# A change to a kernel

A Trainium2 kernel in raw Bass. Each change is traced through the code before it is run; then its result is given, and at the end why.

## The inputs

From the reference program:

~~~python
D_MODEL = 1024
BATCH = 1
SEQ = 256
DEPTH = 2
RET_HEADS = 4
RET_QK_DIM = 128
RET_V_DIM = 256
MLSTM_HEADS = 4
MLSTM_QK_DIM = 128
MLSTM_V_DIM = 256
CONV_WIDTH = 4
CHUNK = 128
D_FF = -(-8 * D_MODEL // (3 * 256)) * 256
ROPE_BASE = 10000.0
NORM_EPS = 1e-5
DEEPNORM_ALPHA = (2 * DEPTH) ** 0.25
DEEPNORM_BETA = (8 * DEPTH) ** -0.25
RET_QK = RET_HEADS * RET_QK_DIM
RET_V = RET_HEADS * RET_V_DIM
ML_QK = MLSTM_HEADS * MLSTM_QK_DIM
ML_V = MLSTM_HEADS * MLSTM_V_DIM
IN_SIZES = (RET_QK, RET_QK, RET_V, RET_V, 2 * ML_QK, ML_V, ML_V, MLSTM_HEADS, MLSTM_HEADS, D_MODEL, D_MODEL)
IN_BETA = (1.0, 1.0, DEEPNORM_BETA, 1.0, 1.0, DEEPNORM_BETA, 1.0, 1.0, 1.0, 1.0, 1.0)
IN_OFFSETS = tuple(int(o) for o in np.cumsum(IN_SIZES)[:-1])
D_IN = int(sum(IN_SIZES))
HEAD_DIM = 64
D_MIX = D_MODEL
N_HEADS_TOTAL = D_MIX // HEAD_DIM
N_HEADS_DIL = N_HEADS_TOTAL // 2
N_LRU_BLOCKS = N_HEADS_TOTAL // 4
N_HEADS_SB = N_HEADS_TOTAL // 4
W_DIL = N_HEADS_DIL * HEAD_DIM
def setup_inputs(seed=0):
    out = dict(first_inputs(seed))
    for name, value in second_inputs(seed + 1).items():
        if name != "x":
            out[name + "_2"] = value
    return out
def setup_inputs(seed=0):
    import zlib
    import numpy as np
    out = dict(_drawn_inputs(seed))
    spreads = {}
    factors = {'b_merge': 8.0,
     'conv_b': 8.0,
     'ret_norm_g': 8.0,
     'mlstm_norm_g': 8.0,
     'norm_gain_2': 4.582,
     'conv_b_2': 3.469,
     'gate_a_b_2': 33.561,
     'gate_x_b_2': 22.343}
    for name, (base, spread) in spreads.items():
        noise = np.random.default_rng([zlib.crc32(name.encode()), seed]).standard_normal(out[name].shape)
        drawn = base * np.exp(spread * noise) if base else spread * noise
        out[name] = __import__('jax').numpy.asarray(drawn.astype(out[name].dtype))
    for name, factor in factors.items():
        out[name] = (out[name] * factor).astype(out[name].dtype)
    return out
~~~

## The kernel

This version passes the check below. Parts that the changes do not touch are left out, as marked.

~~~python
from contextlib import ExitStack
import numpy as np
import concourse.bass as bass
from concourse import mybir
F32 = mybir.dt.float32
F32R = mybir.dt.float32r
ALU = mybir.AluOpType
ACT = mybir.ActivationFunctionType
AX = mybir.AxisListType
P = 128
S = 256
D = 1024
DEPTH = 2
# ... lines 14 to 19 left out
RMS_EPS = 1e-6
NEG = -1.0e30
KU = 4
# ... lines 23 to 34 left out
PAR = {}
# ... lines 36 to 77 left out
def units_of(A):
    out = []
    def cols(w, c0, n, skew=0):
# ... lines 81 to 83 left out
        while k0 < ks:
            nk = ks % KU if ks % KU and k0 == ks - 3 * KU - ks % KU else KU
# ... lines 86 to 109 left out
    for l in range(DEPTH):
# ... lines 111 to 118 left out
B1 = ("mv0", "mv1", "gate", "mqk0", "mqk1", "rv0", "rv1", "rq", "rk", "ga0", "ga1", "gb0", "gb1", "rg0", "rg1", "mo0", "mo1",
      "yr0", "yr1", "ym0", "ym1", "out0", "out1", "ff0", "ff1", "ff2", "ff3", "ff4", "ff5", "ff6", "ff7", "ff8", "ff9", "ff10",
      "dn0", "dn1")
B2 = ("q", "k", "av", "ag", "cqk", "b", "cvg", "o0", "o1")
AUX1 = ("gt", "gm", "gb", "d0", "d1", "d2", "d3", "s0", "s1", "v00", "v01", "s2", "v10", "v11", "s3", "v20", "v21", "v30", "v31",
        "tq0", "tq1", "tk0", "tk1", "rs0", "rs1", "rp0", "rs2", "rp1", "rs3", "rp2", "rp3",
        "or0", "or1", "or2", "or3", "om0", "om1", "om2", "om3", "xa00", "xa01", "xa10", "xa11", "f00", "f01", "f10", "f11",
# ... lines 126 to 132 stand in the diff
    "rv0": (("conv 1 1", "d 0", "d 1"), ("conv 1 2", "d 2"), ("conv 1 3", "d 3"), ("silu",)),
    "rv1": ((), ("s 0",), ("s 1", "v 0 0"), ("v 0 1",)),
    "rq": (("s 2", "v 1 0"), ("v 1 1",), ("s 3", "v 2 0"), ("v 2 1",)),
    "rk": (("v 3 0",), ("v 3 1",), ("hm1", "tq 0"), ("tq 1", "hm2")),
    "ga0": ((), (), ("tk 0",), ("tk 1",)),
# ... lines 138 to 143 left out
SIDE2 = {
# ... lines 145 to 149 left out
    "o0": (("cg", "l3"), ("sp 0", "l4")),
    "o1": (("sp 1", "l5"), ()),
}
YPOS = {0: 0, 1: 1, 2: 2, 3: 3, 6: 4, 7: 5, 4: 6, 5: 7}
def tables(units):
    at, end, half, n, h, u = {}, {}, {}, 0, 0, 0
    for l in range(DEPTH):
        for name in B1:
            at[name, l], n = n, n + 1
            u += 1 if name == "gate" else 5 if (name, l) == ("mv0", 0) else 6 if name in ("dn0", "dn1") else 2
            end[name, l] = u
            if name in ("out1", "ff0", "ff1", "dn1") or (l == 1 and name in ("mv0", "mv1")):
                h += 1
                half[name, l] = h
    for l in range(DEPTH):
        for name in B2:
            at[name, l], n = n, n + 1
            u += 2
            end[name, l] = u - 1 + (name == "o1") if name in ("o0", "o1") else u
            if name == "o0":
                end[name, l] = u + 1
            if name == "o1":
                end[name, l] = u
            if name in ("q", "k", "o0", "o1"):
                h += 1
                half[name, l] = h
    assert u == len(units)
    aux, n = {}, 0
    for l in range(DEPTH):
        for name in AUX1:
# ... lines 180 to 186 stand in the diff
    units = units_of(A)
    NU = len(units)
    AT, END, HALF, AUX = tables(units)
    raw_at, cum = [16] * HEAD, [0] * RAW
    for u in range(HEAD, NU):
# ... lines 192 to 194 left out
    with top:
        def sb(name, shape, dt=F32, ctx=top):
            return ctx.enter_context(nc.sbuf_tensor(name, shape, dt))
        def sem(name):
            return top.enter_context(nc.semaphore(name))
        cst = sb("cst", [P, NCST])
        par = sb("par", [P, DEPTH, NPAR])
# ... lines 202 to 206 left out
        X = sb("X", [P, 2, D])
        xh = sb("xh", [P, 8, S], F32R)
        xl = sb("xl", [P, 8, S], F32R)
        rows2 = sb("rows2", [P, D])
# ... lines 211 to 243 left out
        with ExitStack() as areas:
            a4 = lambda n, s, d=F32: sb(n, s, d, areas)
            yh, yl = a4("yh", [P, 8, S], F32R), a4("yl", [P, 8, S], F32R)
# ... lines 247 to 251 left out
            xc = a4("xc", [P, 2, S])
# ... lines 253 to 258 left out
            ee = sb("ee", [P, H, 384], F32, areas)
        ps = [top.enter_context(nc.psum_tensor(f"ps{i}", [P, 512], F32)) for i in range(8)]
        s_raw = [sem(f"s_raw{i}") for i in range(RAW)]
        s_first = [sem(f"s_first{u}") for u in range(HEAD)]
        s_hi, s_lo, s_used, s_half = sem("s_hi"), sem("s_lo"), sem("s_used"), sem("s_half")
# ... lines 264 to 271 stand in the diff
        s_vec, s_act = sem("s_vec"), sem("s_act")
        s_abs, s_exp, s_logf, s_gcol, s_gbias = sem("s_abs"), sem("s_exp"), sem("s_logf"), sem("s_gcol"), sem("s_gbias")
        s_dec, s_conv, s_mqk, s_vstat, s_mvar, s_mstd = (
            sem("s_dec"), sem("s_conv"), sem("s_mqk"), sem("s_vstat"), sem("s_mvar"), sem("s_mstd"))
        s_rot, s_rstat, s_rvar, s_rsd, s_gated, s_sph = (
            sem("s_rot"), sem("s_rstat"), sem("s_rvar"), sem("s_rsd"), sem("s_gated"), sem("s_sph"))
        s_mixed, s_mixh, s_mix, s_gate, s_ffm, s_hidh, s_hid, s_hbias = (
            sem("s_mixed"), sem("s_mixh"), sem("s_mix"), sem("s_gate"), sem("s_ffm"), sem("s_hidh"), sem("s_hid"), sem("s_hbias"))
        s_rope, s_den, s_prob, s_silu, s_yraw, s_yh, s_y = (
            sem("s_rope"), sem("s_den"), sem("s_prob"), sem("s_silu"), sem("s_yraw"), sem("s_yh"), sem("s_y"))
        s_ln, s_tail, s_stick, s_conv2, s_lra, s_lre, s_lrv, s_lrs = (
            sem("s_ln"), sem("s_tail"), sem("s_stick"), sem("s_conv2"), sem("s_lra"), sem("s_lre"), sem("s_lrv"), sem("s_lrs"))
        def C(name, a=0, b=None, rows_=P):
            o, n = CST[name]
            return cst[0:rows_, o + a:o + (n if b is None else b)]
        def R(name, l, a=0, b=None, rows_=P):
            o, n = PAR[name]
# ... lines 289 to 294 stand in the diff
        def main(name, l):
            g = AT[name, l]
            return ps[2 * (g % 2)], ps[2 * (g % 2) + 1]
        def freed(name, l, t):
            g = AT[name, l]
            gates = sum(g > AT["gate", i] for i in range(DEPTH)) if g % 2 == AT["gate", 0] % 2 and t == 1 else 0
            return s_free[2 * (g % 2) + t], g // 2 - gates
        def done(name, l, t=1):
            return (s_half, HALF[name, l]) if t == 0 and (name, l) in HALF else (s_used, END[name, l])
        def aux(name, l):
            i = AUX[name, l]
            return ps[4 + i % 4], s_fill[i % 4], s_drain[i % 4], i // 4
        xT = hml[:, :, :].rearrange("p t c -> p (t c)").rearrange("p (k c) -> p k c", k=8)
        xTsrc = A["xT"].rearrange("(k p) c -> p k c", p=P)
        st6 = small[:, 0:24].rearrange("p (t c s) -> p t c s", t=2, c=2)
        mv2 = small[:, 24:28].rearrange("p (t s) -> p t s", t=2)
        rsd = small[:, 28:30]
# ... lines 312 to 327 left out
        xn = lambda t: sg2[:, 4 * t:4 * t + 4, :].rearrange("p k t -> p (k t)")
# ... lines 329 to 331 left out
        def weights(r, u):
            nk, n = units[u][:2]
# ... lines 334 to 347 left out
        def sync(sp):
            for u in range(NU):
                nk, n, parts, _ = units[u]
                dst = source(u)[:, 0:nk * n].rearrange("p (k c) -> p k c", k=nk)
                if u >= HEAD + RAW:
                    sp.wait_ge(s_lo, 2 * (u - RAW + 1))
                if u in (0, 2, 3):
                    q = max(u - 1, 0)
                    k0, n_ = FIRST[q]
                    sp.dma_start(xT[:, k0:k0 + n_, :], xTsrc[:, k0:k0 + n_, :]).then_inc(s_xT[q], 16)
                for src, c0, w in parts:
                    sp.dma_start(dst[:, :, c0:c0 + w], src).then_inc(landed(u), 16)
                if u == 5:
                    sp.dma_start(par[:, :, :], A["par"].rearrange("l p n -> p l n")).then_inc(s_par, 16)
                if u == 7:
                    sp.dma_start(cst[:, :], A["cst"]).then_inc(s_cst, 16)
                if u == 18:
# ... lines 365 to 371 stand in the diff
            def power(o, in_, n, before, v, after):
                pool.wait_ge(before, v)
                pool.tensor_tensor(o, in_, C("mhalf", 0, n), ALU.pow).then_inc(after, 1)
            def layer_rows(g, b, l):
                pool.dma_start(rows[:, 0, :], A[g][l:l + 1, :].partition_broadcast(P)).then_inc(s_row, 16)
                pool.dma_start(rows[:, 1, :], A[b][l:l + 1, :].partition_broadcast(P)).then_inc(s_row, 16)
            pool.memset(gb[:, 0, :], 1.0).then_inc(s_warm, 1)
            pool.wait_ge(s_cst, 16)
            pool.dma_start(gw[:, :, :], A["gw"][0:4].rearrange("n p c -> p n c")).then_inc(s_gw, 16)
            for l in range(DEPTH):
# ... lines 382 to 385 left out
                for t in range(2):
                    power(rsd[:, t:t + 1], rsd[:, t:t + 1], 1, s_var, 4 * l + t + 1, s_rstd)
                pool.wait_ge(s_xn, 8 * l + 4)
                layer_rows("ln2_g", "ln2_b", l)
                if l == DEPTH - 1:
                    pool.dma_start(rows2[:, :], A["norm_gain"][0:1, :].partition_broadcast(P)).then_inc(s_row2, 16)
                for t in range(2):
                    power(rsd[:, t:t + 1], rsd[:, t:t + 1], 1, s_var, 4 * l + 2 + t + 1, s_rstd)
                    if l == DEPTH - 1:
                        power(rsd[:, t:t + 1], rsd[:, t:t + 1], 1, s_ms, t + 1, s_rms)
            for l in range(DEPTH):
                pool.wait_ge(s_rm, 4 * l + 4)
                gain = A["norm_gain"][l + 1:l + 2, :] if l < DEPTH - 1 else A["final_gain"][0:1, :]
                pool.dma_start(rows2[:, :], gain.partition_broadcast(P)).then_inc(s_row2, 16)
                if l == 1:
                    _, _, drained, n = aux("2l1", 0)
                    pool.wait_ge(drained, n + 1)
                    pool.dma_start(gw[:, :, :], A["gw"][4:8].rearrange("n p c -> p n c")).then_inc(s_gw, 16)
                for t in range(2):
                    power(rsd[:, t:t + 1], rsd[:, t:t + 1], 1, s_ms, 2 * l + 2 + t + 1, s_rms)
        def tensor(pe):
# ... lines 407 to 418 left out
            def open_bank(name, l, t):
                free, v = freed(name, l, t)
                if v > 0:
                    pe.wait_ge(free, v)
                return main(name, l)[t]
            def open_aux(name, l):
                bank, fill, drained, n = aux(name, l)
                if n > 0:
                    pe.wait_ge(drained, n)
                return bank, fill
            def aux_done(name, l):
                _, _, drained, n = aux(name, l)
                pe.wait_ge(drained, n + 1)
            def main_done(name, l, t):
                free, v = freed(name, l, t)
                pe.wait_ge(free, v + 1)
# ... lines 435 to 437 left out
            def x_whole(v):
                def ready(k):
# ... lines 440 to 447 left out
            def x_part(v):
                def ready(k, t):
# ... lines 450 to 452 left out
            def tok3(o, lh, ll, k, t, h_, l_, start):
                mm(o, lh[:, k, tok_half(t)], h_, start)
                mm(o, lh[:, k, tok_half(t)], l_, False)
                return mm(o, ll[:, k, tok_half(t)], h_, False)
# ... lines 457 to 460 left out
            def group(plan, steps, name, l, nu, lh, ll, ready, mode):
                banks = [open_bank(name, l, t) for t in range(2)]
                k, slot = 0, 0
                for i in range(nu):
                    u, nk, h_, l_ = take()
# ... lines 466 to 482 left out
            def half_k(t, bank, lh, ll, ready, k, unit, last, mid=None, mid_at=2):
                u, nk, h_, l_ = unit
# ... lines 485 to 495 left out
            def by_half(name, l, head, tail, lh, ll, ready, mid, mid_at=3):
                k = 0
                for i in range(head):
                    unit = take()
                    for t in range(2):
                        bank = open_bank(name, l, t) if i == 0 else main(name, l)[t]
                        half_k(t, bank, lh, ll, ready, k, unit, False)
                    k += unit[1]
                last = [take() for _ in range(tail)]
                for t in range(2):
                    bank = main(name, l)[t] if head else open_bank(name, l, t)
                    kt = k
                    for unit in last:
                        end = unit is last[-1]
                        half_k(t, bank, lh, ll, ready, kt, unit, end, mid if t == 1 and end else None, mid_at)
                        kt += unit[1]
            def pair(a, b, l, ready, after, third, fifth):
# ... lines 513 to 520 left out
                last = take()
# ... lines 522 to 533 left out
            def gate(l):
                bank = open_bank("gate", l, 0)
                u, nk, h_, l_ = take()
# ... lines 537 to 617 left out
            def gated_ready(tag, l):
                def ready(k):
# ... lines 620 to 622 left out
            def mix_ready(l):
                def ready(k, t=0):
# ... lines 625 to 627 left out
            def hidden_ready(l):
                def ready(k, t=0):
# ... lines 630 to 749 left out
            def lru_gates(l):
# ... lines 751 to 753 left out
                pe.wait_ge(s_gw, 16 * (l + 1))
# ... lines 755 to 761 left out
            def values_and_gates(l):
                bv, bg = open_bank("cvg", l, 0), open_bank("cvg", l, 1)
                for n in range(2):
                    u, nk, h_, l_ = take()
                    pe.wait_ge(s_lo, 2 * u + 2)
                    for kk in range(nk):
                        k = KU * n + kk
                        for t in range(2):
                            tok3(bv[:, 256 * t:256 * t + 256], xh, xl, k, t, h_[:, kk, 0:256], l_[:, kk, 0:256], k == 0 and t == 0)
                        for j in range(2):
                            cs = slice(256 + P * j, 384 + P * j)
                            r = col3(bg[:, S * j:S * j + S], xh, xl, k, h_[:, kk, cs], l_[:, kk, cs], k == 0 and j == 0)
                        if kk == nk - 1:
                            r.then_inc(s_used, 1)
# ... lines 776 to 779 left out
            def project(l, turn_first):
                for c in range(2):
                    name = f"o{c}"
                    bank = [open_bank(name, l, t) for t in range(2)]
                    u, nk, h_, l_ = take()
                    pe.wait_ge(s_lo, 2 * u + 2)
                    for k in range(4):
# ... lines 787 to 799 stand in the diff
                            if t == 0 and k0 == 4:
                                pe.wait_ge(s_lo, 2 * u + 2)
                            for k in (k0, k0 + 1):
                                if t == 0 and c == 0:
                                    y_ready(l, k)
                                r = tok3(main(f"o{c}", l)[t][:, :], yh, yl, k, t, h_[:, k - 4, :], l_[:, k - 4, :], False)
                            if k0 == 6:
                                r.then_inc(s_half if t == 0 else s_used, 1)
                                if t == 1 and c == 0:
                                    turn_first()
            for l in range(DEPTH):
                tag, at = ("xb", 1) if l == 0 else ("2x", 0)
                one = lambda name, mode: group(SIDE2, steps2, name, l, 2, xh, xl, x_whole(4 + l), mode)
                pair("q", "k", l, x_part(4 + l), lambda: turn_x(at, tag, 1, 4 * l, xn(1), s_rm), nothing, nothing)
# ... lines 814 to 818 left out
                project(l, nothing if l == DEPTH - 1 else lambda: turn_x(0, "2x", 0, 4, xn(0), s_rm))
            assert use == NU
        def scalar(act):
# ... lines 822 to 827 left out
            def highs(upto):
                nonlocal high
                while high < min(upto, NU):
# ... lines 831 to 833 left out
                    if u >= RING:
                        act.wait_ge(s_used, u - RING + 1)
                    if units[u][1] == 8:
                        hi, _, src = gate_columns_of(u)
                        act.activation(hi, src, ACT.Copy).then_inc(s_hi, 1)
                    else:
                        act.activation(stretch(wh, u, 0, m), source(u)[:, 0:m], ACT.Copy).then_inc(s_hi, 1)
# ... lines 841 to 844 left out
            def own(r):
                nonlocal count
                count += 1
                r.then_inc(s_act, 1)
                act.wait_ge(s_act, count)
            def main_full(name, l, t=1):
                act.wait_ge(*done(name, l, t))
# ... lines 852 to 865 left out
            def split_x(tag, l, t, v):
                for q in range(2):
                    bank, fill, drained, n = aux(f"{tag}{t}{q}", l)
                    act.wait_ge(fill, n + 1)
                    act.activation(xh[:, 4 * q:4 * q + 4, tok_half(t)], bank[:, :].rearrange("p (k t) -> p k t", k=4), ACT.Copy).then_inc(s_xh, 1)
# ... lines 871 to 874 left out
            def copy_mv(l, t, c):
                main_full(f"mv{c}", l, t)
                act.activation(mv[:, t, 2 * c:2 * c + 2, 0:256], main(f"mv{c}", l)[t][:, :].rearrange("p (h d) -> p h d", h=2),
                               ACT.Copy).then_inc(freed_by(f"mv{c}", l, t), 1)
# ... lines 879 to 881 left out
            def floor_of_max(l):
                act.wait_ge(s_gbias, l + 1)
                bank, _, drained, _ = aux("gb", l)
                act.activation(gcol[:, 1, :, :], bank[:, 0:8].rearrange("p (t h) -> p t h", t=2), ACT.Exp).then_inc(drained, 1)
            def decay(l, h):
                _, _, drained, n = aux(f"d{h}", l)
                act.wait_ge(drained, n + 1)
                act.activation(dd_of(h), dd_of(h), ACT.Exp).then_inc(s_dec, 1)
            def conv_bias(l, i, j):
                if j == 0:
                    name, o0 = f"mqk{i}", PAR["convw"][0] + 16 * i
# ... lines 893 to 898 left out
            def silu_qk(l):
                act.preload_act_table_set("silu_and_others")
                free, v = freed("mqk1", l, 1)
                act.wait_ge(free, v + 1)
                act.activation(mqk[:, :, :], mqk[:, :, :], ACT.Silu).then_inc(s_mqk, 1)
            def ml_values(l, h, t):
                bank, _, drained, _ = aux(f"v{h}{t}", l)
# ... lines 906 to 908 left out
                act.activation(hml[:, t, DV * h:DV * h + DV], bank[:, 0:256], ACT.Copy).then_inc(drained, 1)
            def copy_rv(l, c):
                main_full(f"rv{c}", l)
                for t in range(2):
                    act.activation(rv[:, t, col_half(c)], main(f"rv{c}", l)[t][:, :], ACT.Copy).then_inc(freed_by(f"rv{c}", l, t), 1)
            def ret_turn(l, which, t):
                bank, fill, drained, n = aux(f"t{which}{t}", l)
                act.wait_ge(fill, n + 1)
                dst = rqT if which == "q" else rkT
                act.activation(dst[:, :, tok_half(t)], bank[:, :].rearrange("p (h c) -> p h c", h=4), ACT.Copy).then_inc(drained, 1)
            def ret_values(l, h):
                bank, _, drained, _ = aux(f"rp{h}", l)
                act.wait_ge(s_rstat, 4 * l + h + 1)
                act.activation(hret[:, :, DV * h:DV * h + DV], bank[:, :].rearrange("p (t d) -> p t d", t=2), ACT.Copy).then_inc(drained, 1)
# ... lines 923 to 932 left out
            def out_gate(l, i):
                name = ("rg0", "rg1", "mo0", "mo1")[i]
                main_full(name, l)
                for t in range(2):
                    if i:
                        act.wait_ge(s_gated, 8 * l + 2 * (i - 1) + t + 1)
                    bank, free = main(name, l)[t], freed_by(name, l, t)
                    if i < 2:
                        act.activation(tmp[t][:, :], bank[:, :], ACT.Silu).then_inc(free, 1)
                    else:
                        act.activation(tmp[t][:, :], bank[:, :], ACT.Tanh, scale=0.5).then_inc(free, 1)
            def spread(l, tag, kp, dst, gain):
                bank, fill, _, n = aux(f"{tag}{kp}", l)
                act.wait_ge(fill, n + 1)
                for k2 in range(2):
                    k = 2 * kp + k2
                    r = act.activation(dst[:, k, :], bank[:, S * k2:S * k2 + S], ACT.Copy, scale=R(gain, l, k, k + 1))
                r.then_inc(s_sph, 1)
            def mix_high(l, c):
                act.wait_ge(s_mixed, 2 * l + c + 1)
                act.activation(mxh[:, 4 * c:4 * c + 4, :], ga[:, 4 * c:4 * c + 4, :], ACT.Copy).then_inc(s_mixh, 1)
            def first_ff(l, j, t):
                main_full(f"ff{j}", l, t)
                if j == 1:
                    free, v = freed("ff0", l, t)
                    act.wait_ge(free, v + 1)
                act.activation(tmp[t][:, 0:256], main(f"ff{j}", l)[t][:, 0:256], ACT.Silu).then_inc(s_gate, 1)
            def hidden_turn(l, j, t):
                bank, fill, drained, n = aux(f"f{j}{t}", l)
                act.wait_ge(fill, n + 1)
                act.activation(hdh[:, 2 * j:2 * j + 2, tok_half(t)], bank[:, 0:256].rearrange("p (k t) -> p k t", k=2), ACT.Copy).then_inc(s_hidh, 1)
            def hidden(l, j):
                name = f"ff{j}"
                main_full(name, l)
                a_, b_ = tmp[(2 * j) % 4], tmp[(2 * j + 1) % 4]
                if j >= 4:
                    act.wait_ge(s_hid, 9 * l + j - 3)
                act.activation(a_[:, :], main(name, l)[0][:, :], ACT.Silu).then_inc(freed_by(name, l, 0), 1)
# ... lines 971 to 981 stand in the diff
                    highs(use - 1 + RING)
                take(tail)
                highs(use - tail + RING)
                evac(0)
                for i in range(tail):
                    if i == tail - 1:
                        mid()
                    highs(use - tail + i + 1 + RING)
                evac(1)
# ... lines 991 to 1004 left out
            for q, (k0, n) in enumerate(FIRST):
                act.wait_ge(s_xT[q], 16)
                act.activation(xh[:, k0:k0 + n, :], xT[:, k0:k0 + n, :], ACT.Copy).then_inc(s_xh, (1, 1, 2)[q])
# ... lines 1008 to 1015 left out
            for l in range(DEPTH):
                one = lambda name, evac=None, nu=2, quiet=False: group(SIDE1, name, l, nu, evac, quiet)
                if l == 0:
                    for c in range(2):
                        one(f"mv{c}", lambda: [copy_mv(l, t, c) for t in range(2)], 2 if c else 5)
                    act.wait_ge(s_par, 16)
# ... lines 1022 to 1033 left out
                for n, (dst, o0) in enumerate(((ga, 0), (gb, 8))):
                    for b in range(2):
                        one(f"{'gb' if n else 'ga'}{b}", lambda: merge_gate(l, dst, f"{'gb' if n else 'ga'}{b}", 4 * b, o0))
# ... lines 1037 to 1043 left out
                by_half("out1", l, 0, 2, lambda t: None, lambda: split_x("xa", l, 0, 2 * l + 1))
                pair(lambda t: first_ff(l, 0, t), lambda t: first_ff(l, 1, t), l, lambda: split_x("xa", l, 1, 2 * l + 1),
                     lambda: hidden_turn(l, 0, 0), lambda: hidden_turn(l, 0, 1))
                for j in range(2, 11):
                    one(f"ff{j}", lambda: hidden(l, j))
                one("dn0", None, 6, True)
# ... lines 1050 to 1056 stand in the diff
                act.activation(qk2[:, t, 0:8, :], main("q", l)[t][:, :].rearrange("p (h d) -> p h d", h=8), ACT.Copy,
                               scale=-0.125).then_inc(freed_by("q", l, t), 1)
            def copy_k(l, t):
                main_full("k", l, t)
                act.activation(qk2[:, t, 8:16, :], main("k", l)[t][:, :].rearrange("p (h d) -> p h d", h=8), ACT.Copy).then_inc(freed_by("k", l, t), 1)
            def rope_turn(l, c):
                for t in range(2):
                    bank, fill, drained, n = aux(f"2r{c}{t}", l)
                    act.wait_ge(fill, n + 1)
                    act.activation(qkT[:, 4 * c:4 * c + 4, tok_half(t)], bank[:, :].rearrange("p (g c) -> p g c", g=4), ACT.Copy).then_inc(drained, 1)
            def dil_exp(l, pr):
                for h in (2 * pr, 2 * pr + 1):
                    _, _, drained, n = aux(f"2S{h}", l)
                    act.wait_ge(drained, n + 1)
                    for t, (a, z) in enumerate(spans):
                        k = 2 * h + t
                        r = act.activation(tp[h % 4][:, a:z], tp[h % 4][:, a:z], ACT.Exp, bias=dmin[:, k:k + 1], scale=-1.0,
                                           accum_out=dden[:, k:k + 1])
                    r.then_inc(s_den, 1)
            def dil_turn(l, pr):
                for hh in range(2):
                    bank, fill, drained, n = aux(f"2T{2 * pr + hh}", l)
                    act.wait_ge(fill, n + 1)
                    act.activation(probT[hh], bank[:, 0:384], ACT.Copy).then_inc(drained, 1)
            def y_high(k):
                act.activation(yh[:, k, :], sg2[:, k, :], ACT.Copy).then_inc(s_yh, 1)
            def dil_out(l, pr):
                _, _, drained, n = aux(f"2V{pr}", l)
                act.wait_ge(drained, n + 1)
                y_high(pr)
            def copy_av(l):
                main_full("av", l)
                for t in range(2):
                    act.activation(av[:, t, :], main("av", l)[t][:, :], ACT.Copy).then_inc(freed_by("av", l, t), 1)
            def tanh_half(k, bank):
                act.activation(sg2[:, k:k + 2, :].rearrange("p k t -> p (k t)"), bank[:, :], ACT.Tanh, scale=0.5).then_inc(s_silu, 1)
# ... lines 1093 to 1096 left out
            def copy_cqk(l):
                main_full("cqk", l)
                for b in range(2):
                    act.activation(cqk[:, 2 * b:2 * b + 2, :].rearrange("p k t -> p (k t)"), main("cqk", l)[b][:, :], ACT.Copy).then_inc(
                        freed_by("cqk", l, b), 1)
            def stick_exp(l, g):
                _, _, drained, n = aux(f"2c{2 * g}", l)
                act.wait_ge(drained, n + 1)
                _, _, drained, n = aux(f"2c{2 * g + 1}", l)
# ... lines 1106 to 1113 left out
            def stick_weights(l, g):
                for h in (2 * g, 2 * g + 1):
                    _, _, drained, n = aux(f"2k{h}", l)
                    act.wait_ge(drained, n + 1)
                    act.activation(zz[:, h, :], zz[:, h, :], ACT.Exp).then_inc(s_stick, 1)
            def stick_out(l, g):
                _, _, drained, n = aux(f"2p{g}", l)
                act.wait_ge(drained, n + 1)
                y_high(6 + g)
            def lru_in(l):
# ... lines 1124 to 1126 left out
                o0 = PAR["convw2"][0]
                for j in range(2):
                    r = act.activation(xc[:, j, :], b0[:, S * j:S * j + S], ACT.Identity, bias=R("convb2", l, j, j + 1),
                                       scale=par[:, l, o0 + 4 * j + 3:o0 + 4 * j + 4])
# ... lines 1131 to 1144 left out
            def lru_root(l):
# ... lines 1146 to 1148 left out
                act.activation(lr[2][:, :, :], lr[2][:, :, :], ACT.Exp, scale=0.5).then_inc(s_lrs, 1)
# ... lines 1150 to 1154 left out
            def stick_gate(l):
                main_full("cvg", l)
                bv, bg = main("cvg", l)
                act.activation(cv[:, :, :], bv[:, :].rearrange("p (t c) -> p t c", t=2), ACT.Copy).then_inc(freed_by("cvg", l, 0), 1)
# ... lines 1159 to 1162 left out
            for l in range(DEPTH):
# ... lines 1164 to 1181 left out
                take(2)
                highs(use - 2 + RING)
                for t in range(2):
                    if t == 1:
# ... lines 1186 to 1193 stand in the diff
                for step in plan.get(name, ((),) * 12)[i]:
                    kind, *at = step.split()
                    if kind in steps:
                        steps[kind](l, *map(int, at))
                lows(high)
            def lows(upto):
                nonlocal low
                while low < min(upto, limit, NU):
                    u = low
                    nk, n = units[u][:2]
                    a = nk // 2 * n if halved == u else 0
# ... lines 1205 to 1208 left out
                    else:
                        dve.tensor_tensor(stretch(wl, u, a, nk * n), source(u)[:, a:nk * n], f32(stretch(wh, u, a, nk * n)),
                                          ALU.subtract).then_inc(s_lo, 1 if a else 2)
                    low += 1
            def first_half_low():
                nonlocal halved, limit
                u = low
                if u < high:
                    nk, n = units[u][:2]
# ... lines 1218 to 1229 left out
            def own(r):
                nonlocal count
                count += 1
                r.then_inc(s_vec, 1)
                return count
            def after(n):
                dve.wait_ge(s_vec, n)
            def main_full(name, l, t=1):
                dve.wait_ge(*done(name, l, t))
            def freed_by(name, l, t):
                return freed(name, l, t)[0]
            def main_done(name, l, t):
                free, v = freed(name, l, t)
                dve.wait_ge(free, v + 1)
            def aux_full(name, l):
                bank, fill, drained, n = aux(name, l)
                dve.wait_ge(fill, n + 1)
                return bank, drained
# ... lines 1248 to 1293 left out
            def running_max(l):
# ... lines 1295 to 1300 left out
                bank, _ = aux_full("gb", l)
# ... lines 1302 to 1309 left out
            def conv_tap(l, i, j):
                if j == 0:
                    return
                name, o0, tap, s = f"mqk{i}", PAR["convw"][0] + 16 * i, 3 - j, j
# ... lines 1314 to 1317 left out
                for m in range(4):
                    o, x_ = mqk[:, 4 * i + m, s:S], main(name, l)[m // 2][:, S * (m % 2):S * (m % 2) + S - s]
# ... lines 1320 to 1330 left out
            def ml_values(l, h, t):
                bank, _ = aux_full(f"v{h}{t}", l)
                k = 2 * h + t
                dve.bn_stats(small[:, 96 + 6 * k:102 + 6 * k], bank[:, 0:256]).then_inc(s_vstat, 1)
            def ml_variance(l):
# ... lines 1336 to 1339 left out
                _, _, drained, n = aux("v31", l)
# ... lines 1341 to 1355 left out
            def rotate(l, which):
                name = "r" + which
                main_full(name, l)
                for t in range(2):
# ... lines 1360 to 1364 left out
                    x_ = bank[:, :].rearrange("p (h c) -> p h c", c=64)
# ... lines 1366 to 1375 left out
                    dve.tensor_tensor(b4_[:, :, 1, :], a4_[:, :, 1, :], b4_[:, :, 1, :], ALU.add).then_inc(s_rot, 1)
            def ret_scores(l, h):
                bank, drained = aux_full(f"rs{h}", l)
# ... lines 1379 to 1381 left out
            def ret_values(l, h):
                bank, _ = aux_full(f"rp{h}", l)
# ... lines 1384 to 1387 left out
            def ret_variance(l):
# ... lines 1389 to 1392 left out
                dve.tensor_scalar(rstd8, rva[:, :, 1], LN_EPS, None, ALU.add).then_inc(s_rvar, 1)
            def ret_normal(l):
                dve.wait_ge(s_rsd, l + 1)
                after(own(dve.scalar_tensor_tensor(out=rneg, in0=rva[:, :, 0], scalar=-1.0, in1=rstd8, op0=ALU.mult, op1=ALU.mult)))
                _, _, drained, n = aux("rp3", l)
# ... lines 1398 to 1402 left out
            def out_gate(l, i):
                name = ("rg0", "rg1", "mo0", "mo1")[i]
                for t in range(2):
# ... lines 1406 to 1411 left out
                    else:
                        dve.scalar_tensor_tensor(out=o, in0=tmp[t][:, :], scalar=1.0, in1=o, op0=ALU.add, op1=ALU.mult).then_inc(s_gated, 1)
            def spread(l, tag, kp, hi, lo, gain, v):
                bank, drained = aux_full(f"{tag}{kp}", l)
# ... lines 1416 to 1421 left out
            def merge(l, name, dst, c):
                main_full(name, l)
                for b in range(2):
                    o = dst[:, 4 * c + 2 * b:4 * c + 2 * b + 2, :].rearrange("p k t -> p (k t)")
                    dve.scalar_tensor_tensor(out=o, in0=o, scalar=1.0, in1=main(name, l)[b][:, :], op0=ALU.add,
                                             op1=ALU.mult).then_inc(freed_by(name, l, b), 1)
                if dst is gb:
                    main_done(name, l, 0)
                    main_done(name, l, 1)
                    o, o2 = ga[:, 4 * c:4 * c + 4, :], gb[:, 4 * c:4 * c + 4, :]
                    dve.tensor_tensor(o, o, o2, ALU.add).then_inc(s_mixed, 1)
                    dve.wait_ge(s_mixh, 2 * l + c + 1)
                    dve.tensor_tensor(mxl[:, 4 * c:4 * c + 4, :], o, f32(mxh[:, 4 * c:4 * c + 4, :]), ALU.subtract).then_inc(s_mix, 1)
            def residual(l, name, t, c, a):
                main_full(name, l, t)
                o = X[:, t, col_half(c)]
                dve.scalar_tensor_tensor(out=o, in0=o, scalar=a, in1=main(name, l)[t][:, :], op0=ALU.mult, op1=ALU.add).then_inc(
                    freed_by(name, l, t), 1)
            def first_columns(l, name, a):
                if name == "out0" and l == 0:
                    dve.wait_ge(s_x, 16)
                else:
                    dve.wait_ge(s_xn, 8 * l + 4 * (name == "dn0"))
                for t in range(2):
                    residual(l, name, t, 0, a)
# ... lines 1447 to 1461 stand in the diff
                after(own(dve.bn_stats(st6[:, t, 1, :], X[:, t, 512:1024])))
                after(own(dve.bn_aggr(mv2[:, t, :], st6[:, t, :, :])))
                dve.tensor_scalar(rsd[:, t:t + 1], mv2[:, t, 1:2], eps, None, ALU.add).then_inc(s_var, 1)
                dve.wait_ge(s_row, 32 * n)
                for c in range(2):
                    o = X[:, t, col_half(c)]
                    own(dve.scalar_tensor_tensor(out=o, in0=o, scalar=mv2[:, t, 0:1], in1=rows[:, 0, col_half(c)], op0=ALU.subtract, op1=ALU.mult))
                dve.wait_ge(s_rstd, 2 * n - 1 + t)
                for c in range(2):
                    after(count - 1 + c)
                    o = X[:, t, col_half(c)]
# ... lines 1473 to 1479 stand in the diff
                    aux_full(f"f0{t}", l)
                name = f"ff{j}"
                dve.tensor_tensor(tmp[2 + t][:, 0:256], tmp[t][:, 0:256], main(name, l)[t][:, 256:512], ALU.mult).then_inc(freed_by(name, l, t), 1)
            def hidden_turn(l, j, t):
                bank, drained = aux_full(f"f{j}{t}", l)
# ... lines 1485 to 1487 left out
            def hidden(l, j):
                name = f"ff{j}"
                main_full(name, l)
                main_done(name, l, 0)
                a_, b_ = tmp[(2 * j) % 4], tmp[(2 * j + 1) % 4]
                dve.tensor_tensor(b_[:, :], a_[:, :], main(name, l)[1][:, :], ALU.mult).then_inc(freed_by(name, l, 1), 1)
# ... lines 1494 to 1496 left out
            def by_half(name, l, head, tail, evac, mid):
                for i in range(head):
                    take()
                    lows(high)
                    highs(use - 1 + RING)
                    lows(high)
                for i in range(tail):
                    take()
                    lows(high)
                    highs(use - 1 - i + RING)
                evac(0)
                lows(high)
                for i in range(tail - 1):
                    lows(high)
                    highs(use - tail + i + 1 + RING)
                mid()
                raise_high(use + RING)
                first_half_low()
                evac(1)
                lows(high)
# ... lines 1517 to 1545 left out
            def before_layers():
                dve.wait_ge(s_par, 16)
# ... lines 1548 to 1636 left out
            def silu_end(l, name, b, k, n):
                dve.wait_ge(s_silu, 4 * l + n)
                v = sg2[:, k:k + 2, :].rearrange("p k t -> p (k t)")
                dve.scalar_tensor_tensor(out=v, in0=v, scalar=1.0, in1=main(name, l)[b][:, :], op0=ALU.add, op1=ALU.mult).then_inc(
# ... lines 1641 to 1645 left out
            def stick_scores(l, g):
                for h in (2 * g, 2 * g + 1):
                    bank, drained = aux_full(f"2c{h}", l)
                    dve.scalar_tensor_tensor(out=zz[:, h, :], in0=bank[:, 0:384], scalar=0.125, in1=C("negs"), op0=ALU.mult,
                                             op1=ALU.add).then_inc(drained, 1)
            def stick_tail(l, g):
                dve.wait_ge(s_ln, 2 * l + g + 1)
                dve.scalar_tensor_tensor(out=fe[g], in0=fz[g], scalar=0.0, in1=fe[g], op0=ALU.max, op1=ALU.add).then_inc(s_tail, 1)
            def stick_sums(l, g):
                for h in (2 * g, 2 * g + 1):
                    bank, drained = aux_full(f"2k{h}", l)
                    dve.tensor_tensor(zz[:, h, :], zz[:, h, :], bank[:, 0:384], ALU.subtract).then_inc(drained, 1)
            def stick_out(l, g):
                bank, drained = aux_full(f"2p{g}", l)
                y_out(l, 6 + g, bank[:, 0:S], drained)
            def lru_in(l):
                dve.wait_ge(s_conv2, l + 1)
                o0, b0 = PAR["convw2"][0], main("b", l)[0]
# ... lines 1664 to 1672 left out
            def lru_log(l):
                for name in ("2l0", "2l1"):
                    _, _, drained, n = aux(name, l)
# ... lines 1676 to 1680 left out
            def lru_power(l):
# ... lines 1682 to 1684 left out
                dve.tensor_scalar(flat(lr[2]), flat(lr[2]), 1e-36, None, ALU.max).then_inc(s_lrv, 1)
# ... lines 1686 to 1697 left out
            for l in range(DEPTH):
# ... lines 1699 to 1719 left out
                if l == 0:
                    dve.wait_ge(s_xn, 16)
                for t in range(2):
                    if t == 1:
                        if l < DEPTH - 1:
                            split_x("2x", 0, 0, 5)
# ... lines 1726 to 1736 stand in the diff
        block.scalar(scalar)
        block.vector(vector)
        block.tensor(tensor)
_INS = ["w_in", "w_proj_ret", "w_proj_mlstm", "w_out", "ln1_g", "ln1_b", "w_gate_up", "w_down", "ln2_g", "ln2_b", "w_in_2", "w_out_2"]
def layout(inputs):
    a = {n: np.ascontiguousarray(inputs[n]) for n in _INS}
    g = {n: np.asarray(v) for n, v in inputs.items()}
    a["x"] = np.ascontiguousarray(g["x"].reshape(S, D))
    a["xT"] = np.ascontiguousarray(g["x"].reshape(S, D).T)
    a["norm_gain"] = np.ascontiguousarray(g["norm_gain_2"])
    a["final_gain"] = np.ascontiguousarray(g["final_gain_2"].reshape(1, D))
    par = np.zeros((DEPTH, P, NPAR), np.float32)
# ... lines 1749 to 1751 left out
    col = lambda v: v.reshape(DEPTH, -1, P).transpose(0, 2, 1)
    tap = lambda v: v.reshape(DEPTH, 4, -1, P).transpose(0, 3, 2, 1).reshape(DEPTH, P, -1)
# ... lines 1754 to 1758 left out
    put("bif", np.tile(np.concatenate([g["b_if"], np.zeros((DEPTH, 8), np.float32)], 1), (1, 8))[:, :, None])
# ... lines 1760 to 1783 left out
~~~

## The check

Each version is built for the chip and then run in the instruction-level simulator with its race detector on. The run must end, and the outputs must be finite and agree with the reference within bounds. A version can fail by a data race, a semaphore race, a deadlock, NaN or inf, wrong values, a read of memory that it has not written, or a refusal by the build. The simulator fills memory that was never written with NaN and refuses most reads of bytes that still belong to an earlier tile.

## Change 1, to the kernel above

~~~diff
--- before.py
+++ after.py
@@ -126,7 +126,7 @@
         "xb00", "xb01", "xb10", "xb11")
 AUX2 = ("r00", "r01", "r10", "r11", "S0", "S1", "S2", "S3", "T0", "T1", "S4", "S5", "V0", "T2", "T3", "S6", "S7", "V1", "T4", "T5",
         "V2", "c0", "c1", "T6", "T7", "c2", "c3", "V3", "l0", "l1", "k0", "k1", "k2", "k3", "p0", "p1",
-        "x00", "x01", "x10", "x11")
+        "x00", "x01", "x10", "x11", "e")
 SIDE1 = {
     "mqk0": ((), ("gt",), ("ls1",), ("conv 0 0", "ls2")),
     "mqk1": (("conv 0 1",), ("conv 0 2", "gm"), ("conv 0 3", "scan"), ("conv 1 0", "gb")),
@@ -180,7 +180,7 @@
             aux[name, l], n = n, n + 1
     for l in range(DEPTH):
         for name in AUX2:
-            if (l, name[0]) != (1, "x"):
+            if (l, name[0]) not in ((1, "x"), (0, "e")):
                 aux["2" + name, l], n = n, n + 1
     return at, end, half, aux
 def program(nc, A, out):
@@ -264,8 +264,8 @@
         s_free = [sem(f"s_free{i}") for i in range(4)]
         s_fill = [sem(f"s_fill{i}") for i in range(4)]
         s_drain = [sem(f"s_drain{i}") for i in range(4)]
-        s_cst, s_par, s_x, s_warm, s_gw, s_row, s_row2, s_out = (
-            sem(n) for n in ("s_cst", "s_par", "s_x", "s_warm", "s_gw", "s_row", "s_row2", "s_out"))
+        s_cst, s_par, s_x, s_warm, s_gw, s_row, s_row2, s_out, s_last = (
+            sem(n) for n in ("s_cst", "s_par", "s_x", "s_warm", "s_gw", "s_row", "s_row2", "s_out", "s_last"))
         s_xT = [sem(f"s_xT{q}") for q in range(3)]
         s_xh, s_xl, s_xn, s_rm = sem("s_xh"), sem("s_xl"), sem("s_xn"), sem("s_rm")
         s_var, s_rstd, s_sq, s_ms, s_rms = sem("s_var"), sem("s_rstd"), sem("s_sq"), sem("s_ms"), sem("s_rms")
@@ -289,6 +289,7 @@
             return par[0:rows_, l, o + a:o + (n if b is None else b)]
         ident = C("ident")
         f32 = lambda ap: ap.bitcast(F32)
+        end_of_all = lambda l, t: l == DEPTH - 1 and t == 1
         flat = lambda a: a[:, :, :].rearrange("p k t -> p (k t)")
         tok_half = lambda t: slice(P * t, P * t + P)
         col_half = lambda c: slice(512 * c, 512 * c + 512)
@@ -365,7 +366,10 @@
                     sp.dma_start(X[:, :, :], A["x"].rearrange("(t p) c -> p t c", p=P)).then_inc(s_x, 16)
             for t in range(2):
                 for c in range(2):
-                    sp.wait_ge(s_rm, 4 * 2 + 2 * t + c + 1)
+                    if t == 1 and c == 0:
+                        sp.wait_ge(s_last, 2)
+                    else:
+                        sp.wait_ge(s_rm, 4 * 2 + 2 * t + c + (t == 0))
                     sp.dma_start(out[P * t:P * t + P, col_half(c)], xn(t)[:, col_half(c)]).then_inc(s_out, 16)
             sp.wait_ge(s_out, 64)
         def gpsimd(pool):
@@ -787,13 +791,27 @@
                         if c == 0:
                             y_ready(l, k)
                         for t in range(2):
-                            r = tok3(bank[t][:, :], yh, yl, k, t, h_[:, k, :], l_[:, k, :], k == 0)
+                            if end_of_all(l, t) and c == 1:
+                                if k == 0:
+                                    rest, _ = open_aux("2e", l)
+                                tok3(bank[t][:, 0:256], yh, yl, k, t, h_[:, k, 0:256], l_[:, k, 0:256], k == 0)
+                                r = tok3(rest[:, 0:256], yh, yl, k, t, h_[:, k, 256:512], l_[:, k, 256:512], k == 0)
+                            else:
+                                r = tok3(bank[t][:, :], yh, yl, k, t, h_[:, k, :], l_[:, k, :], k == 0)
                         if k == 3:
                             r.then_inc(s_used, 1)
                         if k % 2 == 1:
                             side(SIDE2, steps2, l, name, k // 2)
                 last = [take(), take()]
                 for t in range(2):
+                    if end_of_all(l, t):
+                        ends = (0, 0, 512, main("o0", l)[1], s_used), (1, 0, 256, main("o1", l)[1], s_used), (1, 256, 512, *aux("2e", l)[:2])
+                        for c, a, z, o, full in ends:
+                            u, nk, h_, l_ = last[c]
+                            for k in range(4, 8):
+                                r = tok3(o[:, 0:z - a], yh, yl, k, t, h_[:, k - 4, a:z], l_[:, k - 4, a:z], False)
+                            r.then_inc(full, 1)
+                        continue
                     for k0 in (4, 6):
                         for c in range(2):
                             u, nk, h_, l_ = last[c]
@@ -971,11 +989,9 @@
                 free, v = freed(name, l, 1)
                 act.wait_ge(free, v + 1)
                 act.activation(hdh[:, 2 * j:2 * j + 2, :].rearrange("p k t -> p (k t)"), b_[:, :], ACT.Copy).then_inc(s_hidh, 1)
-            def squares(t, v, waits):
-                for c in range(2):
-                    act.wait_ge(*waits[c])
-                    r = act.activation(xn(t)[:, col_half(c)], X[:, t, col_half(c)], ACT.Square, accum_out=st6[:, t, c, 0:1])
-                r.then_inc(s_sq, 1)
+            def squares(t, ready, value, rest):
+                act.wait_ge(ready, value)
+                act.activation(rest, X[:, t, 0:512], ACT.Square, scale=D ** -0.5, accum_out=st6[:, t, 0, 0:1]).then_inc(s_sq, 1)
             def by_half(name, l, head, tail, evac, mid):
                 for i in range(head):
                     take()
@@ -1050,7 +1066,7 @@
                 if l == 0:
                     by_half("dn1", l, 4, 2, lambda t: None, lambda: split_x("xb", l, 0, 2))
                 else:
-                    by_half("dn1", l, 3, 3, lambda t: squares(t, 4, [(s_xn, 12 + 2 * t + c + 1) for c in range(2)]),
+                    by_half("dn1", l, 3, 3, lambda t: squares(t, s_xn, 12 + 2 * t + 1, xn(t)[:, 0:512]),
                             lambda: split_x("xb", l, 0, 4))
             def copy_q(l, t):
                 main_full("q", l, t)
@@ -1186,8 +1202,12 @@
                         if l < DEPTH - 1:
                             split_x("2x", 0, 0, 5)
                         highs(use + RING)
-                    waits = [(freed(f"o{c}", l, t)[0], freed(f"o{c}", l, t)[1] + 1) for c in range(2)]
-                    squares(t, 5 + l, waits)
+                    free, v = freed("o0", l, t)
+                    squares(t, free, v + 1, flat(xc) if end_of_all(l, t) else xn(t)[:, 0:512])
+                    if end_of_all(l, t):
+                        act.wait_ge(s_last, 1)
+                        act.wait_ge(s_rms, 6)
+                        act.activation(xn(t)[:, 0:512], xn(t)[:, 0:512], ACT.Copy, scale=rsd[:, t:t + 1]).then_inc(s_last, 1)
         def vector(dve):
             use, low, high, limit, count, halved = 0, 0, 0, NU, 0, -1
             def side(plan, l, name, i):
@@ -1447,15 +1467,38 @@
                 for t in range(2):
                     main_done(name, l, t)
                     own(dve.bn_stats(st6[:, t, 0, :], X[:, t, 0:512]))
-            def mean_square(t, n):
+            def square_sum(x_, start_, sum_):
+                return dve.tensor_tensor_reduce(x_[0], x_[1], x_[1], 1.0 / D, start_, ALU.mult, ALU.add, sum_)
+            def mean_square(t, n, x_ready):
+                x_ready()
+                after(own(square_sum((xn(t)[:, 512:1024], X[:, t, 512:1024]), RMS_EPS, rsd[:, t:t + 1])))
                 dve.wait_ge(s_sq, n)
-                after(own(dve.tensor_tensor(rsd[:, t:t + 1], st6[:, t, 0, 0:1], st6[:, t, 1, 0:1], ALU.add)))
-                dve.tensor_scalar(rsd[:, t:t + 1], rsd[:, t:t + 1], 1.0 / D, RMS_EPS, ALU.mult, ALU.add).then_inc(s_ms, 1)
+                dve.tensor_tensor(rsd[:, t:t + 1], st6[:, t, 0, 0:1], rsd[:, t:t + 1], ALU.add).then_inc(s_ms, 1)
                 dve.wait_ge(s_row2, 16 * ((n + 1) // 2))
                 dve.wait_ge(s_rms, n)
                 for c in range(2):
                     dve.scalar_tensor_tensor(out=xn(t)[:, col_half(c)], in0=X[:, t, col_half(c)], scalar=rsd[:, t:t + 1], in1=rows2[:, col_half(c)],
                                              op0=ALU.mult, op1=ALU.mult).then_inc(s_rm, 1)
+            def last_rows(l):
+                o, x_, gain, bank = xn(1), X[:, 1, :], rows2, main("o1", l)[1]
+                residual(l, "o0", 1, 0, 1.0)
+                main_done("o0", l, 1)
+                dve.wait_ge(s_row2, 48)
+                dve.tensor_tensor(o[:, 0:512], x_[:, 0:512], gain[:, 0:512], ALU.mult).then_inc(s_last, 1)
+                main_full("o1", l, 1)
+                after(own(dve.tensor_tensor(x_[:, 512:768], x_[:, 512:768], bank[:, 0:256], ALU.add)))
+                n = own(square_sum((o[:, 768:1024], x_[:, 512:768]), RMS_EPS, rsd[:, 1:2]))
+                own(dve.tensor_tensor(o[:, 512:768], x_[:, 512:768], gain[:, 512:768], ALU.mult))
+                after(n)
+                dve.wait_ge(s_sq, 6)
+                own(dve.tensor_tensor(st6[:, 1, 1, 0:1], st6[:, 1, 0, 0:1], rsd[:, 1:2], ALU.add))
+                rest, _ = aux_full("2e", l)
+                after(own(dve.tensor_tensor(x_[:, 768:1024], x_[:, 768:1024], rest[:, 0:256], ALU.add)))
+                square_sum((o[:, 768:1024], x_[:, 768:1024]), st6[:, 1, 1, 0:1], rsd[:, 1:2]).then_inc(s_ms, 1)
+                dve.wait_ge(s_rms, 6)
+                dve.tensor_scalar(o[:, 512:768], o[:, 512:768], rsd[:, 1:2], None, ALU.mult)
+                dve.scalar_tensor_tensor(out=o[:, 768:1024], in0=x_[:, 768:1024], scalar=rsd[:, 1:2], in1=gain[:, 768:1024],
+                                         op0=ALU.mult, op1=ALU.mult).then_inc(s_rm, 1)
             def normal(l, name, t, a, eps, n):
                 residual(l, name, t, 1, a)
                 main_done(name, l, t)
@@ -1473,7 +1516,7 @@
                     dve.scalar_tensor_tensor(out=o, in0=o, scalar=rsd[:, t:t + 1], in1=rows[:, 1, col_half(c)], op0=ALU.mult,
                                              op1=ALU.add).then_inc(s_xn, 1)
                 if n == 4:
-                    mean_square(t, t + 1)
+                    mean_square(t, t + 1, lambda: dve.wait_ge(s_xn, 12 + 2 * t + 2))
             def first_ff(l, j, t):
                 dve.wait_ge(s_gate, 4 * l + 2 * j + t + 1)
                 if j == 1:
@@ -1726,11 +1769,14 @@
                         lows(high)
                         highs(use - 1 + RING)
                         raise_high(use + RING)
+                    if end_of_all(l, t):
+                        last_rows(l)
+                        continue
                     for c in range(2):
                         residual(l, f"o{c}", t, c, 1.0)
                     if t == 1:
                         first_half_low()
-                    mean_square(t, 2 * l + 2 + t + 1)
+                    mean_square(t, 2 * l + 2 + t + 1, lambda: main_done(f"o1", l, t))
         block = top.enter_context(nc.Block())
         block.sync(sync)
         block.gpsimd(gpsimd)
~~~

### Trace

1. Hunks in order.
- `AUX2`, `tables`: a new aux entry "2e" at l=1 only.
- A new semaphore `s_last` and a helper `end_of_all`.
- Sync: the output waits change, and (t=1,c=0) waits on `s_last`.
- `project`: for l=1, t=1, c=1 the output is split between the `o1` bank and aux "2e". A new tail increments `s_used` twice and the aux fill once.
- ScalarE `squares`: one half only, `scale=D ** -0.5`; the scratch is `xn(t)[:, 0:512]` or `flat(xc)`. A final Copy increments `s_last`.
- VectorE: `square_sum`, a new `mean_square` with `x_ready`, `last_rows`, and the callers.

2. Aux slot of "2e". `AUX1` has 51 names, so 102 entries over two layers. `AUX2` gives 40 at l=0 (102 to 141) and 36 at l=1 (142 to 177). "2e" is index 178: `ps[6]`, n=44. The previous user of the slot is 174, which is `k2` at l=1 (142+32). `open_aux` waits for drain 44. `stick_sums` supplies it, and that needs only the `k2` matmuls from the earlier side steps. No index before 178 moves. `aux_full` waits for fill 45, which the third entry of `ends` gives. The counts match.

3. Does another group open `ps[6]` between k=0 and the tail? The o1 side steps are "sp 1" and "l5". `p0` is 176 and `p1` is 177, so they use `ps[4]` and `ps[5]`. Each group has one start flag, at k=0, on its own bank, so the accumulation holds.

4. `s_used` and `s_half`. Before the change the tail at t=1 incremented `s_used` for c=0 and then c=1. `ends` does the same. With u=NU, `end["o0"]` = u−2+1 = NU−1 and `end["o1"]` = NU. The first increment follows the o0 matmuls, and the second follows the o1 matmuls for columns 0:256. The t=0 pass is unchanged and carries the `s_lo` and `y_ready` waits for both tail units. `turn_first` is `nothing` at l=1. Each wait meets its intended producer.

5. Bank conflicts in the tail. VectorE reads the o0 t=1 bank while TensorE writes the o1 t=1 bank, then reads the o1 bank while TensorE writes `ps[6]`. o0 and o1 have consecutive `g`, so their bank pairs differ. No two engines share a bank.

6. Counts. `s_sq` is 1, 2 at ln2, 3, 4 at l=0 and 5, 6 at l=1. `s_ms` and `s_rms` also reach 6. `s_rm` is 8 after l=0, 10 after l=1 t=0, and 11 after `last_rows`. Sync waits for 9, 10, `s_last`≥2 and 8+2+1+0=11. `s_row2` reaches 48 after three loads. `s_last` goes to 1 on VectorE; ScalarE waits for 1 before making 2. There is no cycle: `s_sq` 6 needs only the o0 residual, `s_rms` 6 needs `s_ms` 6, and VectorE never waits on `s_last`.

7. Values. ScalarE accumulates (x/32)², the sum over 0:512 divided by 1024. `square_sum` adds the remaining columns at `1.0 / D`, seeded with `RMS_EPS`. In `last_rows` the chain is rsd = eps+S(512:768)/D, then st6 = A+rsd, then rsd = st6+S(768:1024)/D. This is the mean square plus eps if the arguments are scale, seed, op0, op1 and accumulator. The Trainium skill does not say what `tensor_tensor_reduce` takes, so the step rests on that reading.

8. `mean_square` ordering. `x_ready` at ln2 waits for `s_xn` 14 and 16, the c=1 writes of X. Those writes read `rsd`, so the new write of `rsd` follows them. In layer 2, `main_done("o1", l, t)` covers the c=1 residual. `after(own(...))` and `s_sq` cover both inputs of the add. Is the c=0 residual ordered before the scaled write? ScalarE waits for it, and VectorE then waits on `s_sq`, which closes it.

9. ScalarE used to wait on each half before writing that half of `xn(t)`; now it waits on c=0 only. The dropped increment came from the instruction directly after the kept one in `residual` or `normal`, with only a `main_full` wait on TensorE between them. The TensorE reads of `xn` (`turn_x`) come before the o0 matmuls of the same layer, and the ScalarE reads of `sg2` (`y_high`) before the last of them. VectorE's new scratch write to `xn(t)[:, 512:1024]` follows `main_done("o1")`, so it follows them too. The `y_out` and low-part lines are left out.

10. `flat(xc)` as scratch: [P,2,256] flattens to 512 columns. The ScalarE write follows the o0 t=1 residual, which follows the projection over all y. The VectorE readers of `xc` are left out. `xc` is allocated in the `areas` stack together with `yh` and `yl`, so within that stack it has its own bytes, and it is only written here.

11. `last_rows`, first part. `main_done("o0", l, 1)` orders the X write before the gain product. The ScalarE Square reads the same X bytes, a read beside a read, and no longer writes `o[:, 0:512]`. The ScalarE Copy reads `o` after `s_last`≥1 and `rsd` after `s_rms`≥6. The add on 512:768 is fenced by `after(own(...))`. `after(n)` covers the read of `rsd`.

12. Is the write of `st6[:, 1, 1, 0:1]` complete before the last `square_sum` reads it? It carries `own` with count m. The next add has m+1, and `after` waits for m+1 on `s_vec`, which only VectorE increments by 1. A value of m+1 needs all m+1 increments, so this write and the gain product on 512:768 are both complete. The second scratch write to `o[:, 768:1024]` follows the first through `after(n)`. The final write follows through `s_ms`, the pool and `s_rms` 6. The write of `rsd` follows the st6 add's read by the same m+1 wait.

13. The final pair. `tensor_scalar(o[:, 512:768], ...)` has no increment. The next instruction writes 768:1024 and increments `s_rm` to 11, and the DMA then reads 512:1024. Does that increment cover the first write? The Trainium skill, "PSUM — Partial Sum Buffer", calls the VectorE queue strict FIFO and says engine-attached updates fire on completion. The Trainium skill, "VectorE: DVE Perf Modes", warns that the next operation can read the previous one's output stale. It also says that one intervening operation removes this. Here the reader is a DMA that starts only after the following VectorE operation has completed, which is further away than that measured case. The two instructions write disjoint columns. The step closes on queue order plus completion of the later instruction, a thinner margin than a dedicated increment.

14. Legality. Each VectorE instruction has at most one PSUM input, all operands start at partition 0, and GpSimd touches only SBUF. One semaphore is added and no memory.

15. Weighing. The counts, banks and sums agree, and no fault certain on every schedule was found. The riskiest new access is the DMA read of `o[:, 512:768]`, closed by `.then_inc(s_rm, 1)` on the next VectorE instruction and the wait for 11; a failure there would be a data race. Second is the unconfirmed argument list of `tensor_tensor_reduce`, where a failure would be a refusal or wrong values. The forecast is a pass.

Verdict before the run: it passes the check (chance of passing: 66 in 100).

### Result

The version passed the check. It also gave the right result on a Trainium2 chip.

## Why change 1 passed

A near version failed with a data race:

~~~text
PsumBankConflict: PSUM bank conflict (core 0): DVE READ(ps3) and the earlier PE WRITE(ps3) both use PSUM bank 3, partitions 0-31, and nothing orders them: the earlier instruction is PE instruction #7327 and engine DVE is only synchronized with PE instructions through #7315.
Prior Instruction I-12143 :  PE Matmult out=[dt.float32@ps3_set+256:[[512, 128], [1, 256]]] in=[dt.float32r@wh0_set+1792:[[2112, 128], [1, 256]], dt.float32r@yl_set+1920:[[2048, 128], [1, 128]]] start_tensor_calc=False stop_tensor_calc=False tile_size=(128, 128) tile_position=(0, 0)  update:S[s_used]++1
[cut]
~~~

From that version to this one (the hunks that bear on the fault; one other is left out):

~~~diff
--- before.py
+++ after.py
@@ -127,5 +127,5 @@
 AUX2 = ("r00", "r01", "r10", "r11", "S0", "S1", "S2", "S3", "T0", "T1", "S4", "S5", "V0", "T2", "T3", "S6", "S7", "V1", "T4", "T5",
         "V2", "c0", "c1", "T6", "T7", "c2", "c3", "V3", "l0", "l1", "k0", "k1", "k2", "k3", "p0", "p1",
-        "x00", "x01", "x10", "x11")
+        "x00", "x01", "x10", "x11", "e")
 SIDE1 = {
     "mqk0": ((), ("gt",), ("ls1",), ("conv 0 0", "ls2")),
@@ -181,5 +181,5 @@
     for l in range(DEPTH):
         for name in AUX2:
-            if (l, name[0]) != (1, "x"):
+            if (l, name[0]) not in ((1, "x"), (0, "e")):
                 aux["2" + name, l], n = n, n + 1
     return at, end, half, aux
@@ -792,5 +792,11 @@
                             y_ready(l, k)
                         for t in range(2):
-                            r = tok3(bank[t][:, :], yh, yl, k, t, h_[:, k, :], l_[:, k, :], k == 0)
+                            if end_of_all(l, t) and c == 1:
+                                if k == 0:
+                                    rest, _ = open_aux("2e", l)
+                                tok3(bank[t][:, 0:256], yh, yl, k, t, h_[:, k, 0:256], l_[:, k, 0:256], k == 0)
+                                r = tok3(rest[:, 0:256], yh, yl, k, t, h_[:, k, 256:512], l_[:, k, 256:512], k == 0)
+                            else:
+                                r = tok3(bank[t][:, :], yh, yl, k, t, h_[:, k, :], l_[:, k, :], k == 0)
                         if k == 3:
                             r.then_inc(s_used, 1)
@@ -800,9 +806,10 @@
                 for t in range(2):
                     if end_of_all(l, t):
-                        for c, a, z in ((0, 0, 512), (1, 0, 256), (1, 256, 512)):
+                        ends = (0, 0, 512, main("o0", l)[1], s_used), (1, 0, 256, main("o1", l)[1], s_used), (1, 256, 512, *aux("2e", l)[:2])
+                        for c, a, z, o, full in ends:
                             u, nk, h_, l_ = last[c]
                             for k in range(4, 8):
-                                r = tok3(main(f"o{c}", l)[t][:, a:z], yh, yl, k, t, h_[:, k - 4, a:z], l_[:, k - 4, a:z], False)
-                            r.then_inc(s_third if (c, a) == (1, 0) else s_used, 1)
+                                r = tok3(o[:, 0:z - a], yh, yl, k, t, h_[:, k - 4, a:z], l_[:, k - 4, a:z], False)
+                            r.then_inc(full, 1)
                         continue
                     for k0 in (4, 6):
@@ -1479,5 +1486,5 @@
                 dve.wait_ge(s_row2, 48)
                 dve.tensor_tensor(o[:, 0:512], x_[:, 0:512], gain[:, 0:512], ALU.mult).then_inc(s_last, 1)
-                dve.wait_ge(s_third, 1)
+                main_full("o1", l, 1)
                 after(own(dve.tensor_tensor(x_[:, 512:768], x_[:, 512:768], bank[:, 0:256], ALU.add)))
                 n = own(square_sum((o[:, 768:1024], x_[:, 512:768]), RMS_EPS, rsd[:, 1:2]))
@@ -1486,6 +1493,6 @@
                 dve.wait_ge(s_sq, 6)
                 own(dve.tensor_tensor(st6[:, 1, 1, 0:1], st6[:, 1, 0, 0:1], rsd[:, 1:2], ALU.add))
-                main_full("o1", l, 1)
-                after(own(dve.tensor_tensor(x_[:, 768:1024], x_[:, 768:1024], bank[:, 256:512], ALU.add)))
+                rest, _ = aux_full("2e", l)
+                after(own(dve.tensor_tensor(x_[:, 768:1024], x_[:, 768:1024], rest[:, 0:256], ALU.add)))
                 square_sum((o[:, 768:1024], x_[:, 768:1024]), st6[:, 1, 1, 0:1], rsd[:, 1:2]).then_inc(s_ms, 1)
                 dve.wait_ge(s_rms, 6)
~~~

The most fragile place is the end of `project`, where VectorE starts on columns 0:256 of the last `o1` result while TensorE still computes 256:512. The deciding rule is in the Trainium skill, "PSUM — Partial Sum Buffer": two engines on one bank × quadrant collide even on disjoint columns. The message applies the same rule.

In the near version both halves went to `main(f"o{c}", l)[t][:, a:z]`. `AT["o1", 1]` is 72+9+8 = 89, odd, so t=1 is `ps3`. The message's matmul writes `ps3_set+256` from `yl_set+1920` (7·256+128: k=7, t=1) and increments `s_used`: the last matmul of `(1, 256, 512)`. The only VectorE read of `ps3` between `dve.wait_ge(s_third, 1)` and `main_full("o1", l, 1)` is the add of `bank[:, 0:256]`. The gap from #7315 to #7327 is 12, matching 4 k × 3 matmuls.

This version sends 256:512 to `aux("2e", l)`, index 178, `ps[6]`. The last writer of `ps3` is then the entry `(1, 0, 256, main("o1", l)[1], s_used)`, and `main_full("o1", l, 1)` waits for its increment. `ps[6]` is opened by `open_aux("2e", l)` (drain 44) and read behind `aux_full("2e", l)` (fill 45). In the original kernel, `residual` read the bank only after `main_full` on the finished group.

The trace in hindsight. Step 5 decided it, on the slot of step 2 and the counts of step 4; these recount correctly.

Step 9's "only a `main_full` wait" is false for `normal`: the wait between the two `s_xn` writes is `after(count - 1 + c)` on `s_vec`. Its "before the o0 matmuls of the same layer" is false for the `turn_x` that layer 0's `project` calls as `turn_first`, after its last o0 matmul; this does no harm, since that call takes the `xn(0)` that layer 0's `mean_square` wrote. Step 10's "only written here" holds only in the sense that the new line never reads `xc`; `lru_in` also writes `xc[:, j, :]`.

Step 7 guessed the arguments of `tensor_tensor_reduce`; the correct values settle that. Steps 9 and 10 rested on left-out lines. For step 13, the detector raised no race on the `tensor_scalar` without an increment, and the chip result was right; the skill pages cited give queue order, not that completion guarantee.

To carry over. When a matmul output is split by columns so that VectorE can start on the first part, compute the PSUM bank of each part and check that no later matmul writes the bank being read. A semaphore for the column range does not protect a shared bank × quadrant.
